# A change to a kernel

A Trainium2 kernel in Tile. Each change is traced through the code before it is run; then its result is given, and at the end why.

## The inputs

From the reference program:

~~~python
D_MODEL = 1024
BATCH = 1
SEQ = 512
DEPTH = 2
GRID_W = 64
CTX_LEN = 256
ROPE_DIM = 64
ROPE_BASE = 10000.0
EPS = 1e-6
HG_HEADS = 4
HG_DIM = 128
HG_W = HG_HEADS * HG_DIM
MLA_HEADS = 4
MLA_NOPE = 128
MLA_ROPE = ROPE_DIM
MLA_V = 128
MLA_Q_RANK = 384
MLA_KV_RANK = 256
DA_HEADS = 4
DA_DIM = ROPE_DIM
DA_V = 2 * DA_DIM
RT_HEADS = 4
RT_K = ROPE_DIM
RT_V = 128
MLP_HIDDEN = 4 * D_MODEL
CHUNK = 64
Q_BLOCK = 128
ADA_STD = 0.5
N_EVEN = (DEPTH + 1) // 2
N_ODD = DEPTH // 2
A_SPLITS = (HG_W, HG_W, HG_W, HG_W, HG_W, MLA_Q_RANK, MLA_KV_RANK, MLA_ROPE)
C_SPLITS = (DA_HEADS * 2 * DA_DIM, DA_HEADS * 2 * DA_DIM, DA_HEADS * DA_V,
            RT_HEADS * RT_K, RT_HEADS * RT_K, RT_HEADS * RT_V, RT_HEADS * RT_V)
A_IN = sum(A_SPLITS)
C_IN = sum(C_SPLITS)
MIX_W = HG_W + MLA_HEADS * MLA_V
kernel_name = "hybrid_hgrn2_mla_diffattn_retnet_dit"
~~~

The reference program's inputs, by name, type and shape:

~~~text
x: float32 [1, 512, 1024]
c: float32 [1, 1024]
ctx: float32 [1, 256, 1024]
c_ctx: float32 [1024]
ada_w: float32 [2, 1024, 6144]
ada_b: float32 [2, 6144]
norm_w: float32 [2, 2, 1024]
w_o: float32 [2, 1024, 1024]
mlp_w1: float32 [2, 1024, 4096]
mlp_w2: float32 [2, 4096, 1024]
a_w_in: float32 [1, 1024, 3264]
hg_lb: float32 [1, 2, 512]
hg_norm: float32 [1, 128]
mla_q_norm: float32 [1, 384]
mla_kv_norm: float32 [1, 256]
mla_w_uq: float32 [1, 384, 768]
mla_w_ukv: float32 [1, 256, 1024]
mla_qk_q: float32 [1, 192]
mla_qk_k: float32 [1, 192]
c_w_in: float32 [1, 1024, 3072]
da_lambda: float32 [1, 4, 64]
da_qk_q: float32 [1, 64]
da_qk_k: float32 [1, 64]
da_subln: float32 [1, 128]
rt_decay: float32 [1, 2, 4]
rt_norm: float32 [1, 128]
~~~

## The kernel

This version passes the check below. Parts that the changes do not touch are left out, as marked.

~~~python
import math
from contextlib import ExitStack
from itertools import islice
import numpy as np
import concourse.bass as bass
import concourse.tile as tile
from concourse import mybir
from concourse.masks import make_identity
from concourse._compat import with_exitstack
F32 = mybir.dt.float32
F32R = mybir.dt.float32r
I32 = mybir.dt.int32
# ... lines 13 to 16 left out
P = 128
D = 1024
KT = 8
NC = 256
NL = 512
T = NC + NL
NT = T // P
CTX, LAT = 1, 0
BOTH = (CTX, LAT)
ONLY = (LAT,)
SIZE = {CTX: NC, LAT: NL}
TILES = {CTX: (0, 1), LAT: (2, 3, 4, 5)}
# ... lines 29 to 35 stand in the diff
def chain(*gens):
    for g in gens:
        yield from g
def steps(items):
    for cost, fn in items:
        fn()
        yield cost
class Duo:
    def __init__(self, t):
        self.t = t
    def at(self, j, s):
        return self.t[s][:, j, :]
    def tok(self, j, i):
        s, k = seg_of(i)
        return self.t[s][:, j, k * P:(k + 1) * P]
class Plane:
    def __init__(self, duo, j):
        self.duo, self.j = duo, j
    def at(self, s):
        return self.duo.at(self.j, s)
    def tok(self, i):
        return self.duo.tok(self.j, i)
class Kernel:
    def __init__(self, ctx, tc, a):
        self.tc, self.nc, self.a = tc, tc.nc, a
        ec = ctx.enter_context
        self.cp = ec(tc.tile_pool(name="const", bufs=1))
        self.wp = ec(tc.tile_pool(name="weights", bufs=1))
        self.tp = ec(tc.tile_pool(name="work", bufs=1))
# ... lines 65 to 82 stand in the diff
        return self.tp.tile([P, NL], F32, tag="p", name=self.uid("p"), bufs=7)[:, :n]
    def duo(self, dt=F32, segs=BOTH):
        t = {}
        if CTX in segs:
# ... lines 87 to 93 stand in the diff
        self.clock += cost
        while self.clock >= self.pace:
            self.clock -= self.pace
            next(self.background, None)
# ... lines 98 to 109 stand in the diff
                done[i] += c
                self.tick(c)
    def braid(self, main, fill, ratio):
        gens, done, wait, seen = [iter(main), iter(fill)], [0.0, 0.0], [None, None], set()
        while gens[0] is not None or gens[1] is not None:
# ... lines 115 to 121 stand in the diff
                if c[0] == "set":
                    seen.add(c[1])
                else:
                    wait[i] = c[1]
            else:
                done[i] += c
                self.tick(c)
    def load(self, name, shape, dt=F32):
# ... lines 130 to 143 left out
        self.adab = self.load("ada_b", (P, 2, 48))
        self.normw = self.load("norm_w", (P, 2, 2, KT))
# ... lines 146 to 152 left out
        self.pv = self.load("pvec", (P, 20))
# ... lines 154 to 158 left out
    def weight(self, src, n=P):
        nc, cols = self.nc, src.shape[-1]
        per = 512 // n
        pieces = {}
        def get(part, k):
            c = k // per
# ... lines 165 to 172 stand in the diff
            return pieces[c][part][:, (k % per) * n:(k % per + 1) * n]
        return get
# ... lines 175 to 179 left out
    def linear(self, w, xs, segs, evac, cut=None):
        nk = len(xs)
        for s in segs:
# ... lines 183 to 190 left out
            yield (nk - (cut or 0)) * 3 * SIZE[s] / 2400
    def linears(self, items, xs, segs, ready):
# ... lines 193 to 199 stand in the diff
                for (w, _), o in zip(items, outs):
                    for j, (wp, xp) in enumerate(PASSES):
                        self.nc.tensor.matmul(o, lhsT=w(wp, k), rhs=xs[k].at(xp, s),
                                              start=(k == 0 and j == 0), stop=(k == nk - 1 and j == 2))
# ... lines 204 to 231 stand in the diff
    def split_scaled(self, hi, lo, src, w):
        self.nc.scalar.activation(hi, src, AF.Identity, scale=w)
        self.nc.vector.scalar_tensor_tensor(lo, src, w, hi.bitcast(F32), op0=ALU.mult, op1=ALU.subtract)
    def rsqrt(self, m, cols):
# ... lines 236 to 239 left out
        for _ in range(3):
            nc.vector.tensor_mul(t, y, y)
            nc.vector.scalar_tensor_tensor(t, t, -0.5, m, op0=ALU.mult, op1=ALU.mult)
            nc.vector.scalar_tensor_tensor(y, t, 1.5, y, op0=ALU.add, op1=ALU.mult)
# ... lines 244 to 250 stand in the diff
            x = planes[s].rearrange("p (t g i) -> p g t i", g=4, i=32)
            for g in range(4):
# ... lines 253 to 259 stand in the diff
    def rstd(self, st, n, eps=EPS, epscol=None):
        m = self.small(tuple(st.shape[1:]))
        if epscol is None:
            self.nc.vector.tensor_scalar(m, st, 1.0 / n, eps, op0=ALU.mult, op1=ALU.add)
        else:
            self.nc.vector.scalar_tensor_tensor(m, st, 1.0 / n, epscol, op0=ALU.mult, op1=ALU.add)
# ... lines 266 to 278 stand in the diff
        for s in segs:
            acc[s] = self.tmp(SIZE[s])
# ... lines 281 to 288 left out
    def norm_apply(self, h, x, A, sh, s, bc, ks=range(KT)):
        nc = self.nc
        for k in ks:
            t = self.tmp(SIZE[s])
            hi, lo = h[k].at(0, s), h[k].at(1, s)
# ... lines 294 to 307 stand in the diff
        return h, gen()
    def last_linear(self, w, xs, segs, ev, x):
        bc = {}
        gen = self.linear(w, xs, segs, ev, 3)
        for s in segs:
            self.tick(next(gen))
            if s == LAT and CTX in segs:
# ... lines 315 to 324 stand in the diff
        s = self.small((2, KT))
        nc.scalar.activation(s, self.cmod, AF.Sigmoid)
        self.cc = self.cp.tile([P, KT, 32], F32, tag="cc", name="cc")
        nc.vector.memset(self.cc, 0.0)
        for r in range(2):
# ... lines 330 to 364 stand in the diff
        nc.vector.tensor_sub(d, self.lbr, self.lbr)
# ... lines 366 to 382 left out
    def gated_out(self, o, G, s, out):
        nc = self.nc
        f = TILES[s][0]
        sq, t = self.tmp(SIZE[s]), self.tmp(SIZE[s])
# ... lines 387 to 398 stand in the diff
        return o[:, :n]
    def hg_proj(self, hd, h, st):
        nc = self.nc
        a = self.a["w_in0"]
        FF, KK = st["FF"], st["KK"] = self.duo(), self.duo()
# ... lines 404 to 412 left out
        QQ, AG = st["QQ"], st["AG"] = self.duo(), self.duo()
# ... lines 414 to 424 left out
    def hg_levels(self, st):
        nc, view = self.nc, self.view
        FF, KK, QQ, AG = (st[x] for x in ("FF", "KK", "QQ", "AG"))
        U = {CTX: self.cx(), LAT: self.lat()}
        dec = {s: self.small(2 * SIZE[s] // P, tag=f"dec{s}", bufs=2) for s in BOTH}
        cur = {s: (FF.t[s], 0, SIZE[s], 0) for s in BOTH}
        for lv in range(7):
            b = 1 << lv
            for s in BOTH:
                n = SIZE[s]
# ... lines 435 to 441 stand in the diff
                nb = n // (2 * b)
# ... lines 443 to 450 left out
                A = AG.at(0, s)
                nc.vector.copy_predicated(A.rearrange("p (a b) -> p a b", a=nch),
# ... lines 453 to 463 stand in the diff
            yield SIZE[s] / P * 0.22
    def hg_tail(self, hd, st, v, out):
        nc = self.nc
        QQ, AG, KX, dec = (st[x] for x in ("QQ", "AG", "KX", "dec"))
        vh = lambda c: v(c)[:, hd * P:(hd + 1) * P]
        S = {}
        S8, S2 = self.lat(shape=(P, 8, P)), self.tmp(NC)
        room = [S8[:, i, :] for i in range(8)] + [S2[:, i * P:(i + 1) * P] for i in range(2)]
        prev = [None, None]
        for c2 in zip((0, 1, 2, 3, 4, 5), (1, 0, 5, 4, 3, 2)):
            for d, c in enumerate(c2):
                if prev[d] is not None:
# ... lines 476 to 482 stand in the diff
                    nc.vector.tensor_copy(new, o[:, :P])
                else:
                    s, j = seg_of(c)
                    i = d * (SIZE[s] // P) + j
                    nc.vector.scalar_tensor_tensor(new, prev[d], dec[s][:, i:i + 1], o[:, :P], op0=ALU.mult, op1=ALU.add)
# ... lines 488 to 494 stand in the diff
                    if (d, c) in S:
                        mm.append((S[d, c], QQ.tok(1 - d, c)))
# ... lines 497 to 504 stand in the diff
        nc.vector.stream_shuffle(a, x, SHUF)
# ... lines 506 to 508 left out
    def softmax2(self, jobs, segs, sc):
# ... lines 510 to 524 stand in the diff
                nc.vector.reduce_max(mx[:, 0, :], oc.rearrange("p (j n) -> p j n", j=2), axis=AX.X)
        neg = self.small(2)
# ... lines 527 to 540 left out
        if nb > 1:
            tot = self.small(2)
# ... lines 543 to 558 stand in the diff
        return pt
    def pv_mm(self, o, v, pt):
        nk = len(pt)
        for k in range(nk):
            for j, (x, z) in enumerate(PASSES):
                self.nc.tensor.matmul(o, lhsT=v(x, k), rhs=pt[k][z], start=(k == 0 and j == 0),
# ... lines 565 to 571 stand in the diff
    def mla_pre(self, h, st):
# ... lines 573 to 589 left out
        sq = {s: self.tmp(SIZE[s]) for s in BOTH}
# ... lines 591 to 595 left out
        nc.vector.tensor_scalar(self.ekr, self.stats(sq, BOTH, rows=64), 1.0 / 192, EPS,
                                op0=ALU.mult, op1=ALU.add)
        self.rope(kr[LAT])
        ckv = st["ckv"] = [self.duo(F32R) for _ in range(2)]
# ... lines 600 to 616 left out
    def mla_prep(self, hd, st):
        nc, a = self.nc, self.a
        cq, ckv, kr = st["cq"], st["ckv"], st["kr"]
        scale = (128 + 64) ** -0.5
# ... lines 621 to 628 stand in the diff
                nc.scalar.activation(qr[s], z, AF.Identity, scale=self.pv[:, 7:8])
                nc.scalar.activation(sq[s], z, AF.Square)
# ... lines 631 to 639 left out
        qrp, krp, eq = st["rope", pr]
        b0, b1 = 64 * hh, 64 * hh + 64
        qn, kp = self.duo(F32R), self.duo(F32R)
        kw, sk = [{s: self.tmp(SIZE[s]) for s in BOTH} for _ in range(2)]
# ... lines 644 to 663 left out
        sc = self.small(NT, tag="sc", bufs=3)
        nc.vector.tensor_scalar(sc, rq, scale, None, op0=ALU.mult)
        yield 2.0
        st["qk", hd] = (qn, kp, qrp, krp, sc, self.small(NT, tag="rs", bufs=3))
    def mla_scores(self, hd, qi, ksegs, st, job):
        qn, kp, qrp, krp, sc, rs = st["qk", hd]
# ... lines 670 to 688 stand in the diff
        nc.scalar.copy(bc, b[:, :NC])
        s, k = seg_of(qi)
        nc.vector.tensor_mul(y[4 + hd].at(s)[:, k * P:(k + 2) * P], o, bc)
    def mla_jobs(self, hd, st, y):
        jobs = []
        for qi, ksegs, c in ((2, BOTH, 1.0), (4, BOTH, 1.0), (0, (CTX,), 0.33)):
            job = {}
            jobs.append(((3.9 * c, lambda qi=qi, ksegs=ksegs, job=job: self.mla_scores(hd, qi, ksegs, st, job)),
                         (3.3 * c, lambda qi=qi, ksegs=ksegs, job=job: self.mla_values(hd, qi, ksegs, st, job, y))))
        return jobs
    def da_lambda(self):
# ... lines 700 to 710 left out
        nc.vector.tensor_scalar(self.nlam, d, -LAM_INIT, None, op0=ALU.add)
        self.subw = self.sp.tile([P, 1], F32, tag="subw", name="subw")
# ... lines 713 to 721 stand in the diff
            nc.scalar.activation(sq, z, AF.Square)
        yield from self.linear(self.weight(a["w_in1"][hd]), h, ONLY, ev)
# ... lines 724 to 735 stand in the diff
            nc.scalar.activation(sk[s], z, AF.Square)
        yield from self.linear(self.weight(a["w_in1"][4 + hd]), h, BOTH, ev)
# ... lines 738 to 740 left out
        for s in BOTH:
            f, n = TILES[s][0], len(TILES[s])
            rx = self.tmp(SIZE[s])
            nc.vector.tensor_copy(rx.rearrange("p (n c d) -> p n c d", c=2, d=64),
                                  rk[:, 2 * f:2 * (f + n)].rearrange("p (n c) -> p n c", c=2).unsqueeze(3)
# ... lines 746 to 761 stand in the diff
        nc.vector.reciprocal(r, tot[:, 1:2])
        nc.vector.scalar_tensor_tensor(w1, r, self.nlam, tot[:, 0:1], op0=ALU.mult, op1=ALU.mult)
        nc.vector.scalar_tensor_tensor(ecol[:, i:i + 1], tot[:, 0:1], EPS, tot[:, 0:1], op0=ALU.mult, op1=ALU.mult)
        for s in BOTH:
            nc.vector.scalar_tensor_tensor(p0[s], p1[s], w1, p0[s], op0=ALU.mult, op1=ALU.add)
# ... lines 767 to 778 stand in the diff
        if qi == 4:
            r = self.rstd(self.stats({LAT: sq}, ONLY), P, epscol=st["ecol", hd])
            nc.vector.tensor_mul(y[hd].at(LAT), t, self.rows(r, LAT, 2))
    def da_jobs(self, hd, st, y):
        job = {}
        st["ecol", hd] = self.small(4, tag="ecol", bufs=2)
        sc = [(2.0, lambda qi=qi: self.da_scores(hd, qi, st, job)) for qi in TILES[LAT]]
        va = [(3.3, lambda qi=qi: self.da_values(hd, qi, st, job, y)) for qi in (2, 4)]
# ... lines 787 to 814 left out
        qp, kp = st["qk", pr] = self.duo(F32R, ONLY), self.duo(F32R)
# ... lines 816 to 839 left out
    def rt_scores(self, hd, st):
        nc = self.nc
        E, C = st["E", hd]
        qp, kp = st["qk", hd // 2]
# ... lines 844 to 850 stand in the diff
            t = self.ptile()
            nc.vector.tensor_mul(t, o, w[:, :NL])
            hi, lo = self.cx(F32R, (P, NL)), self.cx(F32R, (P, NL))
            self.split(hi, lo, t)
            pt.append((hi, lo))
            yield 0.65
# ... lines 857 to 871 stand in the diff
            t = self.duo(F32R, segs)
# ... lines 873 to 885 left out
    def mlp(self, l, h, x, segs, first, ready, last=False):
        nc = self.nc
        for b in range(4):
# ... lines 889 to 903 left out
            for m in range(KT):
# ... lines 905 to 908 left out
                if b == 3 and m == KT - 1 and not last:
                    return self.last_linear(w, hid, segs, ev, x)
# ... lines 911 to 922 stand in the diff
        for k in range(n):
            if k % 2 == 0:
                t = self.duo(segs=segs)
            y.append(Plane(t, k % 2))
# ... lines 927 to 955 stand in the diff
        self.weave(self.hg_levels(hg[0]), chain(self.hg_gate(0, h, hg[0]), self.hg_proj(1, h, hg[1])), 1.5)
        for hd in range(1, 4):
            nxt = self.hg_proj(hd + 1, h, hg[hd + 1]) if hd < 3 else iter(())
            self.weave(chain(self.hg_tail(hd - 1, hg[hd - 1], v, y[hd - 1]), self.hg_levels(hg[hd])),
                  chain(self.hg_gate(hd, h, hg[hd]), nxt), 1.5)
        st = {}
# ... lines 962 to 977 stand in the diff
        h, ready = self.norm(x, self.A[0][1], self.mod[0][:, 24:32, :], bc)
        bc = self.mlp(0, h, x, BOTH, first, ready)
# ... lines 980 to 994 stand in the diff
        self.rt_decay()
        rs = {}
        def attend():
            late = []
            for hd in range(4):
                yield ("wait", ("prep", hd))
                sc, va = self.da_jobs(hd, st, y)
                yield from steps(sc[:1] + late + sc[1:3] + va[:1] + sc[3:])
                yield ("set", ("head", hd))
                late = va[1:]
            yield from steps(late)
        def prepare():
            yield ("set", ("prep", 0))
            for hd in range(1, 4):
                if hd > 1:
                    yield ("wait", ("head", hd - 2))
                yield from self.da_prep(hd, h, st)
                yield ("set", ("prep", hd))
                yield from self.rt_gate(hd - 1, h, rs)
            yield ("wait", ("head", 2))
# ... lines 1015 to 1021 stand in the diff
        self.rt_table(0, rs)
        gen, rs["rv"] = self.v_tiles(self.rows_weight(a["w_rv"]), h)
        self.run(gen)
        del h, st
        y += self.pairs(ONLY, 4)
# ... lines 1027 to 1033 stand in the diff
        self.mlp(1, h, x, ONLY, first, ready, True)
        for k in range(KT):
# ... lines 1036 to 1048 left out
    rows = NL // 64
    row = np.repeat(np.arange(rows, dtype=np.float32), 64)
# ... lines 1051 to 1062 left out
def _layout(i):
    i = {k: np.asarray(v) for k, v in i.items()}
    f = {}
# ... lines 1066 to 1073 stand in the diff
    kr = w[:, 3200:3264]
# ... lines 1075 to 1091 left out
    pv = np.zeros((P, 20), np.float32)
# ... lines 1093 to 1118 left out
~~~

## The check

Each version is built for the chip and then run in the instruction-level simulator with its race detector on. The run must end, and the outputs must be finite and agree with the reference within bounds. A version can fail by a data race, a semaphore race, a deadlock, NaN or inf, wrong values, a read of memory that it has not written, or a refusal by the build. The simulator fills memory that was never written with NaN and refuses most reads of bytes that still belong to an earlier tile. Tile gives a tile its slot at its first write; tiles of one tag take their slots in the order in which the code first writes them, while other ready work may be reordered; a deadlock over slots is found when the kernel is built.

## Change 1, to the kernel above

~~~diff
--- before.py
+++ after.py
@@ -29,7 +29,8 @@
 EPS = 1e-6
 LAM_INIT = 0.8 - 0.6 * math.exp(-0.3)
 SHUF = [(i + 16) % 32 for i in range(32)]
-RATIO = 1.6
+RATIO0, RATIO1 = 1.2, 1.8
+BANKS = {"mm": 2, "sc": 2, "tr": 1, "st": 1, "pv": 1, "ad": 1}
 PASSES = ((0, 0), (0, 1), (1, 0))
 def seg_of(i):
     return (CTX, i) if i < 2 else (LAT, i - 2)
@@ -65,18 +66,24 @@
         self.sp = ec(tc.tile_pool(name="small", bufs=1))
         self.pp = ec(tc.tile_pool(name="psum", bufs=1, space=bass.MemoryType.PSUM))
         self.dp = ec(tc.tile_pool(name="dram", bufs=1, space=bass.MemoryType.DRAM))
-        self.n = 0
+        self.n, self.side = 0, 1
         self.clock, self.pace, self.background = 0.0, 4.0, iter(())
     def uid(self, s):
         self.n += 1
         return f"{s}_{self.n}"
     def ps(self, tag="mm"):
-        return self.pp.tile([P, 512], F32, tag=tag, name=self.uid(tag), bufs={"mm": 3, "aux": 5}[tag])
+        return self.pp.tile([P, 512], F32, tag=tag, name=self.uid(tag), bufs=BANKS[tag])
+    def side_ps(self):
+        return self.ps("tr" if self.side == 0 else "st")
     def lat(self, dt=F32, shape=(P, 2, NL)):
-        return self.tp.tile(list(shape), dt, tag="lat", name=self.uid("lat"), bufs=22)
+        return self.tp.tile(list(shape), dt, tag="lat", name=self.uid("lat"), bufs=20)
     def cx(self, dt=F32, shape=(P, 2, NC)):
         return self.tp.tile(list(shape), dt, tag="ctx", name=self.uid("ctx"), bufs=20)
+    def pieces(self, dt=F32):
+        return self.wp.tile([P, 2, 512], dt, tag="ast", name=self.uid("ast"), bufs=3)
     def tmp(self, n=NL, dt=F32):
+        if self.side == 0:
+            return self.ptile(n)
         tag, bufs = ("tmp", 4) if n > NC else ("tmpc", 4)
         return self.tp.tile([P, n], dt, tag=tag, name=self.uid(tag), bufs=bufs)
     def ptile(self, n=NL):
@@ -87,7 +94,8 @@
             t[CTX] = self.cx(dt)
         t[LAT] = self.lat(dt)
         return Duo(t)
-    def small(self, cols, tag="sm", bufs=28, dt=F32):
+    def small(self, cols, tag=None, bufs=24, dt=F32):
+        tag = tag or f"sm{self.side}"
         shape = [P, cols] if isinstance(cols, int) else [P] + list(cols)
         return self.sp.tile(shape, dt, tag=tag, name=self.uid(tag), bufs=bufs)
     def tick(self, cost):
@@ -98,12 +106,17 @@
     def run(self, gen):
         for c in gen:
             self.tick(c)
+    def step(self, gen, side):
+        self.side = side
+        c = next(gen, None)
+        self.side = 1
+        return c
     def weave(self, main, fill, ratio):
         done = [0.0, 0.0]
         gens = [iter(main), iter(fill)]
         while gens[0] is not None or gens[1] is not None:
             i = 0 if gens[1] is None or (gens[0] is not None and done[0] * ratio <= done[1]) else 1
-            c = next(gens[i], None)
+            c = self.step(gens[i], i)
             if c is None:
                 gens[i] = None
             else:
@@ -115,7 +128,7 @@
             free = [gens[i] is not None and (wait[i] is None or wait[i] in seen) for i in range(2)]
             assert any(free)
             i = 0 if free[0] and (not free[1] or done[0] * ratio <= done[1]) else 1
-            c = next(gens[i], None)
+            c = self.step(gens[i], i)
             if c is None:
                 gens[i] = None
             elif isinstance(c, tuple):
@@ -165,8 +178,8 @@
             if c not in pieces:
                 w = min(512, cols - c * 512)
                 st = self.stage(src[:, c * 512:c * 512 + w])
-                hi = self.wp.tile([P, 512], F32R, tag="whi", name=self.uid("whi"), bufs=4)
-                lo = self.wp.tile([P, 512], F32R, tag="wlo", name=self.uid("wlo"), bufs=4)
+                hi = self.wp.tile([P, 512], F32R, tag="whi", name=self.uid("whi"), bufs=6)
+                lo = self.wp.tile([P, 512], F32R, tag="wlo", name=self.uid("wlo"), bufs=6)
                 nc.scalar.copy(hi[:, :w], st)
                 (nc.gpsimd if n == P else nc.vector).tensor_sub(lo[:, :w], st, hi[:, :w].bitcast(F32))
                 pieces[c] = (hi, lo)
@@ -193,7 +206,7 @@
         nk = len(xs)
         for s in segs:
             next(ready)
-            outs = [self.ps("mm" if s == LAT else "aux")[:, :SIZE[s]] for _ in items]
+            outs = [self.ps("mm" if s == LAT else "sc")[:, :SIZE[s]] for _ in items]
             for k in range(nk):
                 if k == 4 and s != segs[-1]:
                     next(ready)
@@ -204,28 +217,43 @@
             for (_, evac), o in zip(items, outs):
                 evac(s, o)
             yield len(items) * nk * 3 * SIZE[s] / 2400
-    def token_major(self, w, xs, n, tiles, evac, ready=None, lead=0):
+    def token_major(self, w, xs, n, evac, ready=None, lead=0):
         nk = len(xs)
-        outs = [self.ps("mm" if j < 2 else "aux")[:, :n] for j in range(len(tiles))]
+        outs = {}
         if ready is not None:
             next(ready)
         for k in range(nk + lead):
             if ready is not None and k in (lead - 1, lead):
                 next(ready)
             cost = 0.0
-            for i, o in zip(tiles, outs):
+            for i, tag in zip(range(NT), ("sc", "sc", "tr", "pv", "ad", "mm")):
                 kk = k if i < 2 else k - lead
                 if not 0 <= kk < nk:
                     continue
+                if kk == 0:
+                    outs[i] = self.ps(tag)[:, :n]
                 for j, (wp, xp) in enumerate(PASSES):
-                    self.nc.tensor.matmul(o, lhsT=xs[kk].tok(xp, i), rhs=w(wp, kk),
+                    self.nc.tensor.matmul(outs[i], lhsT=xs[kk].tok(xp, i), rhs=w(wp, kk),
                                           start=(kk == 0 and j == 0), stop=(kk == nk - 1 and j == 2))
                 cost += 3 * n / 2400
             if k < nk + lead - 1:
                 yield cost
-        for i, o in zip(tiles, outs):
-            evac(i, o)
+        for i in range(NT):
+            evac(i, outs[i])
         yield cost
+    def token_pairs(self, w, xs, evac):
+        nk = len(xs)
+        for p in range(NT // 2):
+            o = self.ps()
+            for c in range(2):
+                for k in range(nk):
+                    for j, (wp, xp) in enumerate(PASSES):
+                        self.nc.tensor.matmul(o[:, c * NC:(c + 1) * NC], lhsT=xs[k].tok(xp, 2 * p + c), rhs=w(wp, k),
+                                              start=(k == 0 and j == 0), stop=(k == nk - 1 and j == 2))
+                if c == 0:
+                    yield nk * 3 * NC / 2400
+            evac(p, o)
+            yield nk * 3 * NC / 2400
     def split(self, hi, lo, src):
         self.nc.scalar.copy(hi, src)
         self.nc.vector.tensor_sub(lo, src, hi.bitcast(F32))
@@ -244,7 +272,7 @@
         return y
     def stats(self, planes, segs, ones=None, rows=P):
         ones = self.ones if ones is None else ones
-        o = self.ps(tag="aux")
+        o = self.side_ps()
         c = 0
         for s in segs:
             n = SIZE[s] // P
@@ -253,7 +281,7 @@
                 self.nc.tensor.matmul(o[32 * g:32 * g + 32, c:c + 32 * n], lhsT=ones[:rows], rhs=x[:rows, g],
                                       start=True, stop=True, tile_position=(0, 32 * g))
             c += 32 * n
-        t = self.small(192, tag="tr", bufs=2)[:, :c]
+        t = self.small(192, tag=f"tr{self.side}", bufs=2)[:, :c]
         self.nc.vector.transpose(t, o[:, :c])
         t = t.rearrange("p (t c i) -> p t c i", i=16, c=2)
         return t[:, :, :, 0] if ones is self.half else t[:, :, 0, 0]
@@ -266,13 +294,13 @@
         if len(m.shape) > 2:
             m = m.rearrange("p a b -> p (a b)")
         return self.rsqrt(m, m.shape[1])
-    def spread(self, cols, s):
-        o = self.ps(tag="aux")
+    def spread(self, cols, s, tag=None):
+        o = self.ps(tag) if tag else self.side_ps()
         for k in range(len(TILES[s])):
             self.nc.tensor.transpose(o[:, k * P:(k + 1) * P], cols(k), self.ident)
         return o[:, :SIZE[s]]
-    def rows(self, r, s, first=0):
-        return self.spread(lambda k: r[:, TILES[s][k] - first:TILES[s][k] - first + 1].to_broadcast([P, P]), s)
+    def rows(self, r, s, first=0, tag=None):
+        return self.spread(lambda k: r[:, TILES[s][k] - first:TILES[s][k] - first + 1].to_broadcast([P, P]), s, tag)
     def norm_sums(self, x, segs):
         nc = self.nc
         acc = {}
@@ -294,14 +322,14 @@
             nc.vector.scalar_tensor_tensor(t, x[k].at(s), A[:, k, s:s + 1], bc, op0=ALU.mult, op1=ALU.mult)
             nc.scalar.activation(hi, t, AF.Identity, bias=sh[:, k, s:s + 1])
             nc.vector.scalar_tensor_tensor(lo, t, sh[:, k, s:s + 1], hi.bitcast(F32), op0=ALU.add, op1=ALU.subtract)
-    def norm(self, x, A, sh, bc):
+    def norm(self, x, A, sh, bc, *tag):
         segs = tuple(s for s in BOTH if s in bc)
         h = [self.duo(F32R, segs) for _ in range(KT)]
         def gen():
             self.norm_apply(h, x, A, sh, segs[0], bc[segs[0]]())
             yield
             if len(segs) > 1:
-                o = bc[segs[1]]()
+                o = bc[segs[1]](*tag)
                 yield
                 self.norm_apply(h, x, A, sh, segs[1], o)
                 yield
@@ -315,10 +343,10 @@
                 r, f = self.norm_sums(x, (CTX,))
             self.tick(next(gen))
         if CTX in segs:
-            o = self.rows(r, CTX, f)
+            o = self.rows(r, CTX, f, "st")
             bc[CTX] = lambda: o
         rl, fl = self.norm_sums(x, ONLY)
-        bc[LAT] = lambda: self.rows(rl, LAT, fl)
+        bc[LAT] = lambda tag="tr": self.rows(rl, LAT, fl, tag)
         return bc
     def ada_setup(self):
         nc = self.nc
@@ -330,35 +358,48 @@
             nc.vector.tensor_mul(self.cc[:, :, r], self.cmod[:, r, :], s[:, r, :])
         self.mod = [self.cp.tile([P, 48, 2], F32, tag=f"mod{l}", name=f"mod{l}") for l in range(2)]
         self.A = [[self.cp.tile([P, KT, 2], F32, tag=f"A{l}{n}", name=f"A{l}{n}") for n in range(2)] for l in range(2)]
-    def ada(self, l, rnd, wide=False, chunks=range(4)):
-        nc = self.nc
-        for c in chunks:
-            o = self.ps()
-            for k in range(KT):
-                if wide:
-                    if k % 2 == 0:
-                        w2 = self.lat()
-                        nc.sync.dma_start(w2, self.a["ada_w"][l, rnd, c, k:k + 2].rearrange("c p n -> p c n"))
-                    st = w2[:, k % 2, :]
-                else:
-                    st = self.wp.tile([P, 512], F32, tag="ast", name=self.uid("ast"), bufs=6)
-                    nc.sync.dma_start(st, self.a["ada_w"][l, rnd, c, k])
-                for g in range(4):
-                    nc.tensor.matmul(o[32 * g:32 * g + 32, :P], lhsT=self.cc[:, k, :],
-                                     rhs=st[:, g * P:(g + 1) * P], start=(k == 0), stop=(k == KT - 1),
-                                     tile_position=(0, 32 * g))
-                if k % 2:
-                    yield 0.7
-            tr = self.small(192, tag="tr", bufs=2)[:, :P]
-            nc.vector.transpose(tr, o[:, :P])
-            t0 = rnd * 16 + c * 4
-            nc.vector.tensor_tensor(self.mod[l][:, t0:t0 + 4, :], tr.rearrange("p (t r) -> p t r", r=32)[:, :, 0:2],
-                                    self.adab[:, l, t0:t0 + 4].unsqueeze(2).to_broadcast([P, 4, 2]), op=ALU.add)
-            if t0 // 8 in (1, 4):
-                n, k = t0 // 32, t0 % 8
-                nc.vector.scalar_tensor_tensor(self.A[l][n][:, k:k + 4, :], self.mod[l][:, t0:t0 + 4, :], 1.0,
-                                               self.normw[:, l, n, k:k + 4].unsqueeze(2).to_broadcast([P, 4, 2]),
-                                               op0=ALU.add, op1=ALU.mult)
+    def ada_out(self, l, t0, n, o):
+        nc = self.nc
+        tr = self.tmp()[:, :32 * n]
+        nc.vector.transpose(tr, o)
+        mod = self.mod[l][:, t0:t0 + n, :]
+        nc.vector.tensor_tensor(mod, tr.rearrange("p (t r) -> p t r", r=32)[:, :, 0:2],
+                                self.adab[:, l, t0:t0 + n].unsqueeze(2).to_broadcast([P, n, 2]), op=ALU.add)
+        for m, first in enumerate((8, 32)):
+            a, b = max(t0, first), min(t0 + n, first + 8)
+            if a < b:
+                nc.vector.scalar_tensor_tensor(self.A[l][m][:, a - first:b - first, :], mod[:, a - t0:b - t0, :], 1.0,
+                                               self.normw[:, l, m, a - first:b - first].unsqueeze(2)
+                                               .to_broadcast([P, b - a, 2]), op0=ALU.add, op1=ALU.mult)
+    def ada_load(self, c):
+        tiles = []
+        for i in range(4):
+            w = self.pieces() if c == 3 and i else self.lat()
+            self.nc.sync.dma_start(w.rearrange("p a b -> p (a b)"), self.a["ada_w0"][c, i])
+            tiles.append(w.rearrange("p a (g n) -> p a g n", g=4))
+        return tiles
+    def ada_first(self, c, tiles):
+        o = self.ps()[:, :P]
+        for k in range(KT):
+            for g in range(4):
+                self.nc.tensor.matmul(o[32 * g:32 * g + 32, :], lhsT=self.cc[:, k, :], rhs=tiles[k // 2][:, k % 2, g, :],
+                                      start=(k == 0), stop=(k == KT - 1), tile_position=(0, 32 * g))
+            if k % 2:
+                yield 0.6
+        self.ada_out(0, 4 * c, 4, o)
+    def ada(self, rnd):
+        nc = self.nc
+        o = self.ps("ad")
+        for k in range(KT):
+            for j in range(2):
+                w = self.pieces()
+                nc.sync.dma_start(w.rearrange("p a b -> p (a b)"), self.a["ada_w"][rnd - 1, k, j])
+                for g in range(2):
+                    c = 64 * j + 32 * g
+                    nc.tensor.matmul(o[c:c + 32, :], lhsT=self.cc[:, k, :], rhs=w[:, g, :], start=(k == 0),
+                                     stop=(k == KT - 1), tile_position=(0, c))
+                yield 0.5
+        self.ada_out(rnd // 3, rnd % 3 * 16, 16, o)
     def hg_bounds(self):
         nc = self.nc
         d, s = self.small(8), self.small(8)
@@ -387,12 +428,13 @@
         nc.scalar.activation(sq, o, AF.Square)
         nc.vector.tensor_mul(t, o, G)
         r = self.rstd(self.stats({s: sq}, (s,)), P)
+        yield 2.5
         nc.vector.tensor_mul(out, t, self.rows(r, s, f))
     @staticmethod
     def view(t, off, dims):
         return bass.AP(t.tensor, t[:].offset + off, [list(t[:].ap[0])] + [list(x) for x in dims])
     def level(self, kx, qx, n):
-        o = self.ps(tag="aux")
+        o = self.ps("sc" if self.side == 0 else "st")
         for c in range(n // P):
             self.nc.tensor.matmul(o[:, c * P:(c + 1) * P], lhsT=kx[:, c * P:(c + 1) * P],
                                   rhs=qx[:, c * P:(c + 1) * P], start=True, stop=True)
@@ -435,7 +477,7 @@
                 nch = n // P
                 Q, K = QQ.t[s], KK.t[s]
                 Tt, toff, tn, uoff = cur[s]
-                kx, qx = (self.ptile(n), self.ptile(n)) if s == LAT else (self.tmp(n), self.tmp(n))
+                kx, qx = self.tmp(n), self.tmp(n)
                 halves = ((2 * b, n // (2 * b)), (n + b, 2), (1, b))
                 nc.scalar.copy(qx.rearrange("p (a b c) -> p a b c", b=2, c=b), view(Q, 0, halves))
                 nc.scalar.copy(kx.rearrange("p (a b c) -> p a b c", b=2, c=b), view(K, 0, halves))
@@ -453,11 +495,11 @@
                                           self.masks[:, lv, :].unsqueeze(1).to_broadcast([P, nch, P]),
                                           self.level(kx, qx, n).rearrange("p (a b) -> p a b", a=nch))
                 yield nch * 0.22
-        KX = st["KX"] = self.duo()
+        KX = st["KX"] = Duo(U)
         st["dec"] = dec
         for s in BOTH:
             for d in range(2):
-                o = self.ps(tag="aux")
+                o = self.ps("tr")
                 for c in range(SIZE[s] // P):
                     nc.tensor.transpose(o[:, c * P:(c + 1) * P], KK.t[s][:, d, c * P:(c + 1) * P], self.ident)
                 nc.scalar.copy(KX.at(d, s), o[:, :SIZE[s]])
@@ -476,7 +518,7 @@
                     S[d, c] = prev[d]
                 if c == (5, 2)[d]:
                     continue
-                o = self.ps(tag="aux")
+                o = self.ps("tr")
                 nc.tensor.matmul(o[:, :P], lhsT=KX.tok(d, c), rhs=vh(c), start=True, stop=True)
                 new = room.pop(0)
                 if prev[d] is None:
@@ -488,7 +530,7 @@
                 prev[d] = new
             yield 0.44
         for s in BOTH:
-            o = self.ps()
+            o = self.ps("pv")
             for j, c in enumerate(TILES[s]):
                 mm = [(vh(c), AG.at(0, s)[:, j * P:(j + 1) * P])]
                 for d in range(2):
@@ -497,8 +539,8 @@
                 for n, (l, r) in enumerate(mm):
                     nc.tensor.matmul(o[:, j * P:(j + 1) * P], lhsT=l, rhs=r, start=(n == 0), stop=(n == len(mm) - 1))
             yield SIZE[s] / P * 0.66
-            self.gated_out(o[:, :SIZE[s]], AG.at(1, s), s, out.at(s))
-            yield 0.8
+            yield from self.gated_out(o[:, :SIZE[s]], AG.at(1, s), s, out.at(s))
+            yield 0.4
     def rope(self, x):
         nc = self.nc
         a, b = self.tmp(), self.tmp()
@@ -510,15 +552,15 @@
         nc = self.nc
         nb = len(segs)
         mx, sm = self.small((nb, 2)), self.small((nb, 2))
-        oc = self.ps(tag="aux")
+        oc = self.ps("ad")
         tiles = [{CTX: oc[:, j * NC:(j + 1) * NC]} for j in range(2)]
         for s in segs:
             for j, (terms, qi) in enumerate(jobs):
                 if s == LAT:
-                    tiles[j][s] = self.ps(tag="aux")
+                    tiles[j][s] = self.ps("sc")
                 n = len(terms)
                 for i, (l, r) in enumerate(terms):
-                    nc.tensor.matmul(tiles[j][s], lhsT=l(qi), rhs=r(s), start=(i == 0), stop=(i == n - 1))
+                    nc.tensor.matmul(tiles[j][s], lhsT=l(qi, s), rhs=r(s), start=(i == 0), stop=(i == n - 1))
                 if s == LAT:
                     nc.vector.reduce_max(mx[:, nb - 1, j:j + 1], tiles[j][s], axis=AX.X)
             if s == CTX:
@@ -543,16 +585,17 @@
             nc.vector.tensor_add(tot, sm[:, 0, :], sm[:, 1, :])
             return p, tot
         return p, sm[:, 0, :]
-    def transpose_probs(self, p, segs, room):
+    def transpose_probs(self, p, segs):
         pt = []
         for s in segs:
             for g in range(0, len(TILES[s]), 2):
-                o = self.ps(tag="aux")
+                o = self.ps("tr")
                 for k in range(2):
                     for j in range(2):
                         self.nc.tensor.transpose(o[:, (2 * k + j) * P:(2 * k + j + 1) * P],
                                                  p[j][s][:, (g + k) * P:(g + k + 1) * P], self.ident)
-                hi, lo = room()
+                t = self.pieces(F32R)
+                hi, lo = t[:, 0, :], t[:, 1, :]
                 self.split(hi, lo, o)
                 for k in range(2):
                     pt.append((hi[:, k * NC:(k + 1) * NC], lo[:, k * NC:(k + 1) * NC]))
@@ -565,7 +608,7 @@
                                       stop=(k == nk - 1 and j == 2))
     def v_tiles(self, w, xs, *ready):
         g = [self.lat(F32R) for _ in range(NT)]
-        gen = self.token_major(w, xs, 512, range(NT), lambda i, o: self.split(g[i][:, 0, :], g[i][:, 1, :], o), *ready)
+        gen = self.token_major(w, xs, 512, lambda i, o: self.split(g[i][:, 0, :], g[i][:, 1, :], o), *ready)
         return gen, lambda hd: (lambda part, i: g[i][:, part, hd * P:(hd + 1) * P])
     def rows_weight(self, src):
         return self.weight(src, 512)
@@ -621,8 +664,8 @@
         pr, hh = hd // 2, hd % 2
         if hh == 0:
             vv = st["v", pr] = [self.lat(F32R, (P, 2, 2, 256)) for _ in range(3)]
-            yield from self.token_major(self.weight(a["w_uv"][pr], 256), ckv, 256, range(NT),
-                                        lambda i, o: self.split(vv[i // 2][:, 0, i % 2, :], vv[i // 2][:, 1, i % 2, :], o))
+            yield from self.token_pairs(self.weight(a["w_uv"][pr], 256), ckv, lambda j, o: self.split(
+                vv[j][:, 0].rearrange("p a b -> p (a b)"), vv[j][:, 1].rearrange("p a b -> p (a b)"), o))
             qrp, krp = self.duo(F32R), self.duo(F32R)
             qr, sq = [{s: self.tmp(SIZE[s]) for s in BOTH} for _ in range(2)]
             def ev(s, z):
@@ -670,19 +713,16 @@
         b0, b1 = 64 * (hd % 2), 64 * (hd % 2) + 64
         terms = []
         for i, j in PASSES:
-            terms.append((lambda q, i=i: qn.tok(i, q), lambda s, j=j: kp.at(j, s)))
-            terms.append((lambda q, i=i: qrp.tok(i, q)[b0:b1], lambda s, j=j: krp.at(j, s)[b0:b1]))
+            terms.append((lambda q, s, i=i: qn.tok(i, q), lambda s, j=j: kp.at(j, s)))
+            terms.append((lambda q, s, i=i: qrp.tok(i, q)[b0:b1], lambda s, j=j: krp.at(j, s)[b0:b1]))
         job["p"], tot = self.softmax2([(terms, qi), (terms, qi + 1)], ksegs, sc[:, qi:qi + 2])
         self.nc.vector.reciprocal(rs[:, qi:qi + 2], tot)
     def mla_values(self, hd, qi, ksegs, st, job, y):
         nc = self.nc
         rs, hh, vv = st["qk", hd][5], hd % 2, st["v", hd // 2]
-        o = self.ps()[:, :NC]
-        def room():
-            t = self.lat(F32R)
-            return t[:, 0, :], t[:, 1, :]
-        self.pv_mm(o, lambda part, i: vv[i // 2][:, part, i % 2, hh * P:(hh + 1) * P], self.transpose_probs(job["p"], ksegs, room))
-        b = self.ps(tag="aux")
+        o = self.ps("pv")[:, :NC]
+        self.pv_mm(o, lambda part, i: vv[i // 2][:, part, i % 2, hh * P:(hh + 1) * P], self.transpose_probs(job["p"], ksegs))
+        b = self.ps("tr")
         for k in range(2):
             nc.tensor.transpose(b[:, k * P:(k + 1) * P], rs[:, qi + k:qi + k + 1].to_broadcast([P, P]), self.ident)
         bc = self.tmp(NC)
@@ -713,9 +753,8 @@
         nc.vector.tensor_scalar(self.subw, self.pv[:, 12:13], 1.0 - LAM_INIT, None, op0=ALU.mult)
     def da_prep(self, hd, h, st):
         nc, a = self.nc, self.a
-        qz = [self.lat(F32R) for _ in range(2)]
-        for c in range(2):
-            nc.gpsimd.memset(qz[c][64 - 64 * c:128 - 64 * c].bitcast(F32), 0.0)
+        rows = [slice(0, 64), slice(64, 128)]
+        qs, ks, kl = self.lat(F32R), self.duo(F32R), {LAT: self.cx(F32R, (P, NL)), CTX: self.cx(F32R)}
         qw, sq = self.cx(shape=(P, NL)), self.cx(shape=(P, NL))
         def ev(s, z):
             nc.scalar.activation(qw, z, AF.Identity, scale=self.pv[:, 10:11])
@@ -724,12 +763,10 @@
         rq = self.rstd(self.stats({LAT: sq}, ONLY, self.half), 64)
         yield 1.4
         self.rope(qw)
-        for c in range(2):
-            b = slice(64 * c, 64 * c + 64)
-            self.split(qz[c][b, 0, :], qz[c][b, 1, :], qw[b])
+        for c, b in enumerate(rows):
+            self.split(qs[b, c, :], qs[rows[1 - c], c, :], qw[b])
         sc = self.small(8, tag="sc", bufs=3)
         nc.vector.tensor_scalar(sc, rq, 64 ** -0.5, None, op0=ALU.mult)
-        kp = self.duo(F32R)
         kw, sk = [{LAT: self.cx(shape=(P, NL)), CTX: self.tmp(NC)} for _ in range(2)]
         def ev(s, z):
             nc.scalar.activation(kw[s], z, AF.Identity, scale=self.pv[:, 11:12])
@@ -746,16 +783,25 @@
                                   .to_broadcast([P, n, 2, 64]))
             bc = self.spread(lambda k: rx[:, k * P:(k + 1) * P], s)
             nc.vector.tensor_mul(kw[s], kw[s], bc)
-            self.split(kp.at(0, s), kp.at(1, s), kw[s])
+            for c, b in enumerate(rows):
+                hi = ks.at(c, s)
+                lo = kl[s] if s == LAT else kl[s][:, c, :]
+                self.split(hi[b], lo[b], kw[s][b])
+                nc.gpsimd.tensor_copy(hi[rows[1 - c]], hi[b])
+                if s == CTX:
+                    nc.gpsimd.tensor_copy(lo[rows[1 - c]], lo[b])
             yield 0.4
-        st["qk", hd] = (qz, kp, sc)
+        st["qk", hd] = (qs, ks, kl, sc)
     def da_scores(self, hd, qi, st, job):
         nc = self.nc
-        qz, kp, sc = st["qk", hd]
+        qs, ks, kl, sc = st["qk", hd]
         jobs = []
         for c in range(2):
-            jobs.append(([(lambda q, x=x, c=c: qz[c][:, x, (q - 2) * P:(q - 1) * P],
-                           lambda s, z=z: kp.at(z, s)) for x, z in PASSES], qi))
+            b = slice(64 * c, 64 * c + 64)
+            tile = lambda q: slice((q - 2) * P, (q - 1) * P)
+            jobs.append(([(lambda q, s, c=c: qs[:, c, tile(q)], lambda s, c=c: ks.at(c, s)),
+                          (lambda q, s, c=c, b=b: qs[b, c, tile(q)] if s == LAT else qs[:, c, tile(q)],
+                           lambda s, c=c, b=b: kl[s][b] if s == LAT else kl[s][:, c, :])], qi))
         i = qi - 2
         (p0, p1), tot = self.softmax2(jobs, BOTH, sc[:, 2 * i:2 * i + 2])
         r, w1, ecol = self.small(1), self.small(1), st["ecol", hd]
@@ -767,12 +813,11 @@
         job[qi] = p0
     def da_values(self, hd, qi, st, job, y):
         nc = self.nc
-        o = self.ps()[:, :NC]
-        room = lambda: (self.wp.tile([P, NL], F32R, tag="ast", name=self.uid("ast"), bufs=6), self.cx(F32R, (P, NL)))
-        self.pv_mm(o, st["v"](hd), self.transpose_probs([job[qi], job[qi + 1]], BOTH, room))
+        o = self.ps("pv")[:, :NC]
+        self.pv_mm(o, st["v"](hd), self.transpose_probs([job[qi], job[qi + 1]], BOTH))
         c = slice((qi - 2) * P, qi * P)
         if qi == 2:
-            st["sq"], st["t"] = self.cx(shape=(P, NL)), self.cx(shape=(P, NL))
+            st["sq"], st["t"] = self.ptile(), self.ptile()
         sq, t = st["sq"], st["t"]
         nc.scalar.activation(sq[:, c], o, AF.Square)
         nc.scalar.activation(t[:, c], o, AF.Identity, scale=self.subw)
@@ -844,7 +889,7 @@
         b = slice(64 * (hd % 2), 64 * (hd % 2) + 64)
         pt = st["pt", hd] = []
         for i in range(NT):
-            o = self.ps(tag="aux")
+            o = self.ps(("sc", "sc", "ad")[i % 3])
             for j, (x, z) in enumerate(PASSES):
                 nc.tensor.matmul(o, lhsT=kp.tok(x, i)[b], rhs=qp.at(z, LAT)[b], start=(j == 0), stop=(j == 2))
             w = C[:, 128 - 128 * i:] if i < 2 else E[:, 384 - 128 * (i - 2):]
@@ -857,15 +902,15 @@
         if hd < 3:
             self.rt_table(hd + 1, st)
     def rt_values(self, hd, st, y):
-        o = self.ps()
+        o = self.ps("pv")
         pt, v = st["pt", hd], st["rv"](hd)
         for k in range(NT):
             for j, (x, z) in enumerate(PASSES):
                 self.nc.tensor.matmul(o, lhsT=v(x, k), rhs=pt[k][z], start=(k == 0 and j == 0),
                                       stop=(k == NT - 1 and j == 2))
             yield 0.65
-        self.gated_out(o, st["G", hd], LAT, y[4 + hd].at(LAT))
-        yield 1.8
+        yield from self.gated_out(o, st["G", hd], LAT, y[4 + hd].at(LAT))
+        yield 0.4
     def proj(self, l, y, x, segs):
         ys = []
         for k in range(KT):
@@ -911,12 +956,11 @@
                 self.run(self.linear(w, hid, segs, ev))
     def load_x(self, src, segs=BOTH):
         x = []
-        for k in range(KT):
-            if k % 2 == 0:
-                t = self.duo(segs=segs)
-            x.append(Plane(t, k % 2))
+        for k in range(0, KT, 2):
+            t = self.duo(segs=segs)
+            x += [Plane(t, 0), Plane(t, 1)]
             for s in segs:
-                self.nc.sync.dma_start(x[k].at(s), src(k, s))
+                self.nc.sync.dma_start(t.t[s], src[s][k:k + 2].rearrange("c p n -> p c n"))
         return x
     def pairs(self, segs, n=KT):
         y = []
@@ -927,29 +971,42 @@
         return y
     def main(self, out):
         nc, a = self.nc, self.a
-        x_in = lambda k, s: a["x"][k] if s == LAT else a["ctx"][k]
+        x_in = {LAT: a["x"], CTX: a["ctx"]}
         self.constants()
         x = self.load_x(x_in)
         self.ada_setup()
+        loads = {c: self.ada_load(c) for c in (0, 2)}
+        w = self.rows_weight(a["w_hv"])
+        for k in range(3):
+            w(0, k)
         r, f = self.norm_sums(x, BOTH)
         bc = {s: self.tmp(SIZE[s]) for s in BOTH}
         for s in BOTH:
             nc.scalar.copy(bc[s], self.rows(r, s, f))
-        self.run(self.ada(0, 0, True, (0, 2)))
         h = [self.duo(F32R) for _ in range(KT)]
-        vt = [self.lat() for _ in range(3)]
+        vt = {}
+        def v_out(i, o):
+            if i % 2 == 0:
+                vt[i // 2] = self.lat()
+            nc.scalar.copy(vt[i // 2][:, i % 2, :], o)
         v = lambda i: vt[i // 2][:, i % 2, :]
-        values = self.token_major(self.rows_weight(a["w_hv"]), h, 512, range(NT), lambda i, o: nc.scalar.copy(v(i), o))
+        values = self.token_major(w, h, 512, v_out)
+        mm = lambda c: self.ada_first(c, loads.pop(c))
+        apply = lambda s, ks: self.norm_apply(h, x, self.A[0][0], self.mod[0][:, 0:8, :], s, bc[s], ks)
+        self.run(chain(mm(0), mm(2)))
+        for c in (1, 3):
+            loads[c] = self.ada_load(c)
         for s in BOTH:
-            self.norm_apply(h, x, self.A[0][0], self.mod[0][:, 0:8, :], s, bc[s], range(4))
-        self.weave(islice(values, 4), self.ada(0, 0, True, (1, 3)), 1.0)
+            apply(s, range(4))
+        self.run(islice(values, 2))
+        self.weave(islice(values, 2), chain(mm(1), mm(3)), 2.0)
         for s in BOTH:
-            self.norm_apply(h, x, self.A[0][0], self.mod[0][:, 0:8, :], s, bc[s], range(4, 8))
+            apply(s, range(4, 8))
+        self.run(values)
         del x, bc
         self.constants2()
         self.hg_bounds()
-        self.run(values)
-        self.background = chain(*[self.ada(l, r) for l, r in ((0, 1), (0, 2), (1, 0), (1, 1), (1, 2))])
+        self.background = chain(*[self.ada(r) for r in range(1, 6)])
         y = self.pairs(BOTH, 4)
         hg = [{} for _ in range(4)]
         self.run(self.hg_proj(0, h, hg[0]))
@@ -962,16 +1019,27 @@
         self.weave(self.hg_tail(3, hg[3], v, y[3]), self.mla_pre(h, st), 4.0)
         del h, hg, vt
         y += self.pairs(BOTH, 4)
+        self.run(self.background)
         self.run(self.mla_prep(0, st))
-        late = []
-        for hd in range(4):
-            main = list(late)
-            for sc, va in self.mla_jobs(hd, st, y):
-                main = main[:-1] + [sc] + main[-1:] + [va] if main else [sc, va]
-            late = main[-1:]
-            self.weave(steps(main[:-1]), self.mla_prep(hd + 1, st) if hd < 3 else iter(()), 1.0)
-        self.run(steps(late))
-        self.run(self.background)
+        def attend():
+            late = []
+            for hd in range(4):
+                yield ("wait", ("prep", hd))
+                main = list(late)
+                for sc, va in self.mla_jobs(hd, st, y):
+                    main = main[:-1] + [sc] + main[-1:] + [va] if main else [sc, va]
+                late = main[-1:]
+                yield from steps(main[:-1])
+                yield ("set", ("head", hd))
+            yield from steps(late)
+        def prepare():
+            yield ("set", ("prep", 0))
+            for hd in range(1, 4):
+                if hd > 1:
+                    yield ("wait", ("head", hd - 2))
+                yield from self.mla_prep(hd, st)
+                yield ("set", ("prep", hd))
+        self.braid(attend(), prepare(), RATIO0)
         x = self.load_x(x_in)
         bc = self.proj(0, y, x, BOTH)
         first = self.mlp_first(0)
@@ -980,15 +1048,15 @@
         w = self.rows_weight(a["w_dv"])
         for k in range(4):
             w(0, k)
-        h, ready = self.norm(x, self.A[1][0], self.mod[1][:, 0:8, :], bc)
+        h, ready = self.norm(x, self.A[1][0], self.mod[1][:, 0:8, :], bc, "mm")
         y = self.pairs(ONLY, 4)
         st = {}
         gen, st["v"] = self.v_tiles(w, h, ready, 3)
         for c in islice(gen, 4):
             pass
-        xd = [self.dp.tile([P, NL], F32, tag=f"xd{k}", name=f"xd{k}") for k in range(KT)]
-        for k in range(KT):
-            nc.sync.dma_start(xd[k], x[k].at(LAT))
+        xd = self.dp.tile([KT, P, NL], F32, tag="xd", name="xd")
+        for k in range(0, KT, 2):
+            nc.sync.dma_start(xd[k:k + 2].rearrange("c p n -> p c n"), x[k].duo.t[LAT])
         del x
         self.weave(gen, self.da_prep(0, h, st), 1.0)
         self.da_lambda()
@@ -1015,7 +1083,7 @@
             yield from self.rt_gate(3, h, rs)
             for pr in range(2):
                 yield from self.rt_qk(pr, h, rs)
-        self.braid(attend(), prepare(), RATIO)
+        self.braid(attend(), prepare(), RATIO1)
         rs["rel"] = [self.lat(shape=(P, 896)) for _ in range(3)]
         for i, t in enumerate(rs["rel"]):
             nc.sync.dma_start(t, a["reltab"][i])
@@ -1027,7 +1095,7 @@
         self.run(self.rt_scores(0, rs))
         for hd in range(4):
             self.weave(self.rt_scores(hd + 1, rs) if hd < 3 else iter(()), self.rt_values(hd, rs, y), 1.4)
-        x = self.load_x(lambda k, s: xd[k], ONLY)
+        x = self.load_x({LAT: xd}, ONLY)
         bc = self.proj(1, y, x, ONLY)
         first = self.mlp_first(1)
         h, ready = self.norm(x, self.A[1][1], self.mod[1][:, 24:32, :], bc)
@@ -1066,8 +1134,11 @@
     f["x"] = np.ascontiguousarray(i["x"][0].T).reshape(KT, P, NL)
     f["ctx"] = np.ascontiguousarray(i["ctx"][0].T).reshape(KT, P, NC)
     f["cmod"] = np.ascontiguousarray(np.stack([i["c"][0], i["c_ctx"]]).reshape(2, KT, P).transpose(2, 0, 1))
-    aw = i["ada_w"].reshape(2, KT, P, 3, 4, 4, 4, 32)
-    f["ada_w"] = np.ascontiguousarray(aw.transpose(0, 3, 4, 1, 2, 6, 5, 7)).reshape(2, 3, 4, KT, P, 512)
+    aw = i["ada_w"].reshape(2, KT, P, 3, 16, 4, 32).transpose(0, 3, 1, 2, 5, 4, 6).reshape(6, KT, P, 4, 16, 32)
+    f["ada_w0"] = np.ascontiguousarray(
+        aw[0].reshape(4, 2, P, 4, 4, 4, 32).transpose(4, 0, 2, 1, 3, 5, 6)).reshape(4, 4, P, 1024)
+    f["ada_w"] = np.ascontiguousarray(
+        aw[1:].reshape(5, KT, P, 2, 2, 16, 32).transpose(0, 1, 3, 2, 4, 5, 6)).reshape(5, KT, 2, P, 1024)
     f["ada_b"] = np.ascontiguousarray(i["ada_b"].reshape(2, 48, P).transpose(2, 0, 1))
     f["norm_w"] = np.ascontiguousarray(i["norm_w"].reshape(2, 2, KT, P).transpose(3, 0, 1, 2))
     w = i["a_w_in"][0]
~~~

### Trace

1. The diff in order.
   - PSUM tags mm/aux (3+5) become `BANKS` mm 2, sc 2, tr 1, st 1, pv 1, ad 1.
   - `lat` goes 22 to 20. The new `pieces` uses tag ast with 3 tiles of [P,2,512].
   - `tmp`, `small` and `side_ps` depend on `self.side`, which `step` sets. whi/wlo go 4 to 6.
   - `token_major` names a bank per tile, and `token_pairs` is new.
   - `rows`, `spread` and `norm` take a tag, and `last_linear` passes one.
   - `ada` splits into `ada_load`, `ada_first`, `ada` and `ada_out`, with new DRAM layouts.
   - `gated_out` becomes a generator, and KX reuses U.
   - Differential attention packs hi/lo over partition halves.
   - `mla` attention goes through `braid`. `load_x` and `xd` move two planes per DMA.

2. Banks. 2+2+1+1+1+1 = 8, and each [P,512] F32 tile is 2 KiB, so PSUM is exactly full. Old tag names: every printed `tag="aux"` is replaced. `linear`'s body is left out, so its tag is not visible.

3. `token_major` with lead 0. At k=0 tiles 0..5 take sc, sc, tr, pv, ad, mm. `ada_first(1)` and `(3)` run between its steps and take one mm at a time, so two mm slots suffice. `ada_out` takes its scratch from `tmp`, not PSUM. With lead 3 and `norm(..., "mm")`: k=0 takes sc twice, k=2 spreads LAT rows into one mm, and k=3 applies the norm and then takes tr, pv, ad and the second mm. `da_prep` beside it needs mm after the LAT rows are consumed, and st. Both fit.

4. Can "st" lock up in `last_linear`? `o = self.rows(r, CTX, f, "st")` stays live until `norm_apply` for CTX. Next, `norm_sums(x, ONLY)` reaches `stats`, which calls `side_ps()` with side 1: "st" again, with one slot. The second st tile's first write must wait for o's last reader. That reader is `norm_apply` on CTX, later in the code. It needs x's CTX, `A`, `o`, tmpc scratch and h's ctx tiles, and nothing from the LAT statistics. Between instructions that do not depend on each other, only the order of first writes within a tag is fixed here, so those ready instructions go ahead and free the bank. This is a stall, not a cycle.

5. Bank "ad". The background `ada` holds it for 16 steps. In the HGRN phase the other printed users (`softmax2`, `rt_scores`, `token_major`) do not run, and `self.run(self.background)` precedes `mla_prep(0)`. No overlap remains.

6. `lat` at 20 in the HGRN weave. For hd=1: h 8, vt 3, head 0's QQ, AG and KX 3, S8 1, head 1's FF, KK, QQ and AG 4 = 19; y's first pair makes 20. Head 2's FF and KK come on top. Their slots come from head 0's KX, last read by the `KX.tok(d, c)` matmuls into "tr", from QQ and S8, whose last readers are the pv matmuls, and AG, read by `tensor_mul(t, o, G)`; none of these needs a later lat tile. Head 1's U then comes at main cost about 12.4, where the fill has had about 18.6: the gate linear is about 7.7 and each projection about 7.7, so FF/KK precede U, and QQ of head 2 appears to follow (its body is partly left out). Live then: 11+1+4+2+1 = 19. Later tiles may wait for `hg_levels` to finish, which needs nothing behind them. For hd=2, 12 persistent tiles give 19 in the same place.

7. KX on U. `st["KX"] = Duo(U)` is written after the level loop. Earlier accesses to U are ordered by the tile's access history, and dec is a separate small tile. The shapes (P,2,NL) and (P,2,NC) match `KX.at(d, s)`.

8. Start of `main`. x 4 + loads for c=0,2 8 = 12; loads for c=1 take 4, and c=3 takes 1 lat and 3 pieces, making 17. The first four h tiles reach 21, one over, but `ada_first(0)` and `(2)` already release 8. Pieces: exactly 3, freed by `ada_first(3)`.

9. Modulation layout. The column is rnd·2048 + t·128 + g·32 + i. `ada_w` becomes [rnd-1, k, j, p, g, t, i]. The matmul puts group 2j+g on partitions 64j+32g, column t·32+i, and the 32×32 transpose returns partition 32·group+i, column t·32+r. That equals `mod[:, t, r]`. rnd=1: l=0, t0=16; rnd=3: l=1, t0=0, and A gets 8..16; rnd=2: t0=32, and A gets 32..40; rnd=5: l=1, t0=32. `ada_first(2)` fills tiles 8..12, hence A 0..4 before `apply(s, range(4))`; shift 0..4 comes from c=0. Correct.

10. Zero regions. `token_pairs` finishes columns 0..255 before the second half's start flag. The Trainium skill's PSUM page says that flag clears bits, not data, so the finished half survives. `softmax2` halves oc likewise. `ada` groups write different quadrants.

11. Differential attention. `split(qs[b, c], qs[rows[1-c], c], qw[b])` leaves hi on half b and lo on the other; both SBUF inputs of the subtraction start at b, so they share a quadrant. ks holds k hi on both halves after the GpSimd copy. Term one is qhi·khi + qlo·khi. Term two on LAT is rows b only, qhi·klo; on CTX it is qhi·klo + qlo·klo. Every row read is written: kl's LAT halves by c=0 and c=1, kl's CTX by split and copy. On LAT a full-row matmul precedes a half-row one in one bank, but they share array rows. GpSimd touches only SBUF. The Trainium skill says each core owns 16 partitions and does not settle a copy shifted by 64; nothing printed makes it illegal.

12. ast in `transpose_probs`. BOTH gives 1+2 = 3 tiles, exactly the slots, all freed by `pv_mm`. The ring for `p` now also carries sq, t and side-0 scratch. In DA the older heads' p0 tiles are released by transposes that need no further `p` slot, so a full ring waits and then moves. In MLA, bc is written after the transposes that free p.

13. Python and remaining points. `del x, bc` on variables that lambdas captured is allowed, and x is rebound. `values` is sliced 2+2, then run, matching h's two halves. `xd[k:k+2]` is stored before `load_x({LAT: xd}, ONLY)`, tracked as one DRAM tile. Space: +8 KiB for whi/wlo, −8 KiB for lat, ast unchanged, about 2 to 4 KiB for the side tags; the total cannot be formed. Item counts for `linears` are left out; more than two would have to wait for an mm slot.

14. Weighing. No printed line gives wrong data or an unwritten read. The riskiest new access is the second "st" tile in `last_linear`, closed by the CTX norm's independence from LAT statistics. Residual risk lies in slots and unseen counts, so the forecast is a pass, with a build-time deadlock as the main alternative.

Verdict before the run: it passes the check (chance of passing: 72 in 100).

### Result

The version passed the check.

## Why change 1 passed

A near version failed with a data race:

~~~text
PsumBankConflict: PSUM bank conflict (core 0): PE WRITE(ad_2166_11548) and the earlier PE WRITE(ad_2166_11548) both use PSUM bank 7, partitions 0-31, and nothing orders them: the earlier instruction is PE instruction #6537 and engine PE is only synchronized with PE instructions through #6523. PSUM collision: two Tensor Engine matmuls from different row tiles (stationary operands at SBUF partitions 0 and 64, tiling mode 64x128) write the same PSUM bank quadrant (partitions 0-127 and 0-127) without ordering. The PE array runs different row tiles of one tiling mode concurrently; on trn2 this is NRT error 1004 (PSUM_COLLISION) at 4 or more fp32 columns per matmul and silently wrong sums at 1-2 c [cut]
~~~

From that version to this one (the hunks that bear on the fault; one other is left out):

~~~diff
--- before.py
+++ after.py
@@ -561,5 +561,5 @@
                 n = len(terms)
                 for i, (l, r) in enumerate(terms):
-                    nc.tensor.matmul(tiles[j][s], lhsT=l(qi), rhs=r(s), start=(i == 0), stop=(i == n - 1))
+                    nc.tensor.matmul(tiles[j][s], lhsT=l(qi, s), rhs=r(s), start=(i == 0), stop=(i == n - 1))
                 if s == LAT:
                     nc.vector.reduce_max(mx[:, nb - 1, j:j + 1], tiles[j][s], axis=AX.X)
@@ -755,5 +755,5 @@
         nc, a = self.nc, self.a
         rows = [slice(0, 64), slice(64, 128)]
-        qs, ks, kl = self.lat(F32R), self.duo(F32R), {LAT: self.cx(F32R, (P, NL)), CTX: self.tmp(NC, F32R)}
+        qs, ks, kl = self.lat(F32R), self.duo(F32R), {LAT: self.cx(F32R, (P, NL)), CTX: self.cx(F32R)}
         qw, sq = self.cx(shape=(P, NL)), self.cx(shape=(P, NL))
         def ev(s, z):
@@ -786,6 +786,9 @@
             for c, b in enumerate(rows):
                 hi = ks.at(c, s)
-                self.split(hi[b], kl[s][b], kw[s][b])
+                lo = kl[s] if s == LAT else kl[s][:, c, :]
+                self.split(hi[b], lo[b], kw[s][b])
                 nc.gpsimd.tensor_copy(hi[rows[1 - c]], hi[b])
+                if s == CTX:
+                    nc.gpsimd.tensor_copy(lo[rows[1 - c]], lo[b])
             yield 0.4
         st["qk", hd] = (qs, ks, kl, sc)
@@ -797,6 +800,7 @@
             b = slice(64 * c, 64 * c + 64)
             tile = lambda q: slice((q - 2) * P, (q - 1) * P)
-            jobs.append(([(lambda q, c=c: qs[:, c, tile(q)], lambda s, c=c: ks.at(c, s)),
-                          (lambda q, c=c, b=b: qs[b, c, tile(q)], lambda s, b=b: kl[s][b])], qi))
+            jobs.append(([(lambda q, s, c=c: qs[:, c, tile(q)], lambda s, c=c: ks.at(c, s)),
+                          (lambda q, s, c=c, b=b: qs[b, c, tile(q)] if s == LAT else qs[:, c, tile(q)],
+                           lambda s, c=c, b=b: kl[s][b] if s == LAT else kl[s][:, c, :])], qi))
         i = qi - 2
         (p0, p1), tot = self.softmax2(jobs, BOTH, sc[:, 2 * i:2 * i + 2])
~~~

The easiest place to break is bank "ad" in `softmax2`. One tile, `oc = self.ps("ad")`, takes the CTX scores of both jobs, `oc[:, j * NC:(j + 1) * NC]`.

In the near version each job's second CTX term used `qs[b, c, tile(q)]`. Its stationary operand starts at partition 0 for c=0 and at 64 for c=1. The message names exactly that: stationary operands at partitions 0 and 64, mode 64x128, one tile `ad_2166_11548`, nothing ordering them. The pair is those two second terms: no other printed user of "ad" puts half-row operands from both partition 0 and partition 64 into one tile, since both jobs of `mla_scores` share `b0`. Job 1's full-row first matmul lies between them in code, yet the message says PE was synchronized only through #6523.

The deciding rule is in the message, and the Trainium skill's PSUM page agrees: different row tiles may not access one bank at the same time.

This version picks by segment, `qs[b, c, tile(q)] if s == LAT else qs[:, c, tile(q)]`, so every CTX matmul of `da_scores` uses all 128 rows. That needs `kl` on both halves, which `self.cx(F32R)` and `nc.gpsimd.tensor_copy(lo[rows[1 - c]], lo[b])` supply. The extra product is qlo·klo, a legitimate small term. LAT keeps half rows, but each job has its own `self.ps("sc")` tile.

The trace in hindsight. The forecast was right, but the trace did not name the risk that the near run exposes. Step 11 did the useful part: it found the CTX term to be full-row, "qhi·klo + qlo·klo", and checked that every row read is written. It never asked why CTX differs from LAT. Step 10 treated the two halves of `oc` only as a `has_written` matter, and step 14 ranked the "st" tile as riskiest.

Steps 6 and 13 rested partly on left-out lines (the gate and projection bodies, the `linears` item counts, the space total). The result settles these for the check: no slot cycle in "st" or `lat`, no lack of space, and no refusal of the shifted GpSimd copy. Behaviour on a chip: not run.

To carry over. When a change packs matmul operands into partition halves, list for each PSUM tile the start partitions and the tiling mode of the stationary operands written into it; two row tiles of one tiling mode that write the same bank quadrant need an order, even in disjoint columns.
